# A change to a kernel

A Trainium2 kernel in Tile. Each change is traced through the code before it is run; then its result is given, and at the end why.

## The inputs

From the reference program:

~~~python
D_MODEL = 1024
BATCH = 1
SEQ = 256
DEPTH = 2
HEAD_DIM = 64
NSA_HEADS = 8
NSA_KV_HEADS = 2
NSA_GROUP = NSA_HEADS // NSA_KV_HEADS
MOBA_HEADS = 8
MIX_WIDTH = (NSA_HEADS + MOBA_HEADS) * HEAD_DIM
ROT_DIM = HEAD_DIM // 4
ROPE_THETA = 500000.0
CMP_LEN = 32
CMP_STRIDE = 16
CMP_HIDDEN = 256
SLC_BLOCK = 64
SLC_TOPN = 16
WINDOW = 512
MOBA_BLOCK = 256
MOBA_TOPK = 3
Q_BLOCK = 128
SLC_CHUNK = 128
MOBA_CHUNK = 32
D_FF = 2816
EPS = 1e-6
NEG = -1e30
FORCE_BONUS = 1e4
NSA_Q_COLS = NSA_HEADS * HEAD_DIM
NSA_KV_COLS = 3 * 2 * NSA_KV_HEADS * HEAD_DIM
NSA_GATE_COLS = NSA_HEADS * 3
MOBA_COLS = 3 * MOBA_HEADS * HEAD_DIM
IN_COLS = NSA_Q_COLS + NSA_KV_COLS + NSA_GATE_COLS + MOBA_COLS
A_HEADS = 8
IDX_HEADS = 4
IDX_DIM = 64
TOPK_MAX = 256
B_HEADS = 4
B_VDIM = 2 * HEAD_DIM
D_A = A_HEADS * HEAD_DIM
D_B = B_HEADS * B_VDIM
FFN_HIDDEN = -(-8 * D_MODEL // (3 * 256)) * 256
ROPE_THETA_2 = 10000.0
DENSE_Q_BLOCK = 128
SPARSE_Q_BLOCK = 32
POS_OFFSET_MAX = 4096
def setup_inputs(seed=0):
    out = dict(first_inputs(seed))
    for name, value in second_inputs(seed + 1).items():
        if name != "x":
            out[name + "_2"] = value
    return out
def setup_inputs(seed=0):
    import zlib
    import numpy as np
    out = dict(_drawn_inputs(seed))
    spreads = {}
    factors = {'pos_ck': 4.485,
     'norm_ffn2': 2.704,
     'a_q_norm_2': 8.0,
     'a_k_norm_2': 8.0,
     'idx_k_norm_2': 3.909,
     'b_q_norm_2': 6.398,
     'b_k_norm_2': 6.788,
     'b_subln_2': 3.718,
     'ffn_norm_2': 2.725}
    for name, (base, spread) in spreads.items():
        noise = np.random.default_rng([zlib.crc32(name.encode()), seed]).standard_normal(out[name].shape)
        drawn = base * np.exp(spread * noise) if base else spread * noise
        out[name] = __import__('jax').numpy.asarray(drawn.astype(out[name].dtype))
    for name, factor in factors.items():
        out[name] = (out[name] * factor).astype(out[name].dtype)
    return out
~~~

## The kernel

This version passes the check below. Parts that the changes do not touch are left out, as marked.

~~~python
import math
from contextlib import ExitStack, nullcontext
import concourse.bass as bass
import concourse.tile as tile
from concourse import mybir
from concourse._compat import with_exitstack
from concourse.masks import make_identity
F32 = mybir.dt.float32
F32R = mybir.dt.float32r
BF16 = mybir.dt.bfloat16
I32 = mybir.dt.int32
AF = mybir.ActivationFunctionType
# ... lines 13 to 18 stand in the diff
D = 1024
# ... lines 20 to 23 left out
NEG = -1e30
MARK = -3e30
GC = math.sqrt(2.0 / math.pi)
LAM_INIT = [0.8 - 0.6 * math.exp(-0.3 * l) for l in range(DEPTH)]
TWO_PI_PARTS = (6.28125, 0.0019340515136718750, 1.2554228305816650e-06, 6.9531186e-10)
class K:
    def __init__(self, ctx, tc, a, out, n_stage=99, first=0):
        self.ctx, self.tc, self.nc = ctx, tc, tc.nc
        self.a, self.out = a, out
        self.n_stage, self.first = n_stage, first
    def pools(self):
        ctx, tc = self.ctx, self.tc
        self.cp = ctx.enter_context(tc.tile_pool(name="cp", bufs=1))
        self.xp = ctx.enter_context(tc.tile_pool(name="xp", bufs=1))
        self.wp = ctx.enter_context(tc.tile_pool(name="wp", bufs=4))
        self.sp = ctx.enter_context(tc.tile_pool(name="sp", bufs=2))
        self.pp = ctx.enter_context(tc.tile_pool(name="pp", bufs=1, space=PSUM))
    def acc(self, shape=None):
        t = self.pp.tile([128, 512], F32, tag="acc", name="acc", bufs=4)
        return t
    def psS(self):
        return self.pp.tile([128, 512], F32, tag="S", name="psS", bufs=2)
    def psT(self):
        return self.pp.tile([128, 512], F32, tag="T", name="psT", bufs=1)
    def psO(self):
        return self.pp.tile([128, 512], F32, tag="O", name="psO", bufs=1)
# ... lines 50 to 52 left out
        nc, a, cp = self.nc, self.a, self.cp
        self.ident = cp.tile([128, 128], F32, name="ident")
# ... lines 55 to 61 left out
        self.rows = self.op.tile([64, 128], F32, name="rows")
# ... lines 63 to 74 left out
        nc, a, cp = self.nc, self.a, self.cp
# ... lines 76 to 99 left out
        nc, a, cp = self.nc, self.a, self.cp
        self.identb = cp.tile([128, 128], BF16, name="identb")
        nc.vector.tensor_copy(self.identb, self.ident)
        self.caus = cp.tile([128, 256], BF16, name="caus")
# ... lines 104 to 131 left out
        for til, fill in ((self.cmask, NEG), (self.cvalid, 0.0)):
# ... lines 133 to 139 left out
    def wraw(self, src, shape, pieces=1):
        t = self.wp.tile([128] + shape, F32, tag="raw", name="raw", bufs=3)
        if isinstance(src, list):
            for ps_, part in src:
                self.nc.sync.dma_start(t[ps_], part)
            return t
        n = shape[0] // pieces
        for i in range(pieces):
            ks = slice(i * n, (i + 1) * n)
            self.nc.sync.dma_start(t[:, ks], src[:, ks])
        return t
    def weights(self, src, shape, pieces=1):
        nc = self.nc
        with self.tc.high_priority(self.ahead) if self.ahead else nullcontext():
            raw = self.wraw(src, shape, pieces)
            hi = self.wp.tile([128] + shape, F32R, tag="hi", name="hi", bufs=4)
            lo = self.wp.tile([128] + shape, F32R, tag="lo", name="lo", bufs=4)
            n = shape[0] // 2
            for h in range(2):
                hs = slice(h * n, (h + 1) * n)
                self.last_w = (
                    nc.scalar.activation(hi[:, hs], raw[:, hs], AF.Copy),
                    nc.vector.tensor_tensor(lo[:, hs], raw[:, hs], hi[:, hs].bitcast(F32), op=ALU.subtract),
                )
                if h == 0:
                    self.first_w = self.last_w
        return hi, lo
    def rstd_of(self, ms, n, tag):
        nc = self.nc
        w = ms.shape[-1]
        v = self.small(w, tag + "v")
        nc.gpsimd.tensor_scalar(v, ms, 1.0 / n, EPS, op0=ALU.mult, op1=ALU.add)
        r = self.small(w, tag + "r")
        nc.gpsimd.tensor_tensor(r, v, self.neghalf[:, 0:w], op=ALU.pow)
        return r
# ... lines 175 to 178 left out
        self.last = mm(out, al, bh, start=False, stop=stop)
    def behind(self, ins):
        es = ExitStack()
# ... lines 182 to 184 left out
    def split(self, hi, lo, src):
        nc = self.nc
        nc.scalar.activation(hi, src, AF.Copy)
        nc.vector.tensor_tensor(lo, src, hi.bitcast(F32), op=ALU.subtract)
# ... lines 189 to 191 left out
    def to_residual(self, yh, yl, w, nk, scale, after, held=2, fill=False):
        nc = self.nc
        mm = nc.tensor.matmul
        nch = nk // 2
        accs = {}
        def part(c, hl, t, ns):
# ... lines 198 to 202 left out
            for j in range(2):
                k = 2 * c + j
                ah, al = yh(k)[:, ts_], yl(k)[:, ts_]
                for n in ns:
                    cs = slice(n * 512, (n + 1) * 512)
                    mm(accs[t, n], ah, hi[:, j, cs], start=k == 0, stop=False)
                    mm(accs[t, n], ah, lo[:, j, cs], start=False, stop=False)
                    yield 0.46
                for n in ns:
# ... lines 212 to 220 stand in the diff
                for c, hl in tail:
                    for _ in part(c, hl, t, (n,)):
# ... lines 223 to 226 left out
        def run(c, hl):
            if c < nch - held:
                for t in range(2):
                    yield from part(c, hl, t, (0, 1))
# ... lines 231 to 239 stand in the diff
        nc, tc = self.nc, self.tc
        xx = pr.xx
        self.n_ft = -1
        with tc.tile_pool(name="ffn", bufs=2) as fp:
# ... lines 244 to 265 left out
            def total(bank, name):
                low = fp.tile([128, S], F32, tag="low", name="low")
                nc.scalar.copy(low, bank[:, S : 2 * S])
                v = fp.tile([128, S], F32, tag=name, name=name, bufs=5)
                nc.vector.tensor_tensor(v, bank[:, 0:S], low, op=ALU.add)
                return v
            for c in range((NF + 3) // 4):
# ... lines 273 to 290 left out
                for j in range(n):
                    f = 4 * c + j
                    u = total(banks[j], "u")
                    nc.gpsimd.tensor_tensor(sgs[j], sgs[j], pr.rbc, op=ALU.mult)
                    hh = fp.tile([128, S], F32, name="hh")
# ... lines 296 to 314 stand in the diff
                for t in range(2):
                    ts_ = slice(t * 128, (t + 1) * 128)
                    for j in range(4):
                        k = 4 * h + j
                        self.mm3(
                            ps[t][:, 0:n], pr.xh[:, k, ts_], pr.xl[:, k, ts_], hl[h][0][:, j, :], hl[h][1][:, j, :],
                            start=k == 0, stop=k == KT - 1,
# ... lines 322 to 328 stand in the diff
            self.weights(
                w[h * 512 : (h + 1) * 512, c0 : c0 + n].rearrange("(k p) f -> p k f", p=128), [4, n]
# ... lines 331 to 342 left out
    def heads_T(self, dst, src, t, bank, scale=None):
        nc = self.nc
        ps = bank()
        for r in range(4):
            nc.tensor.transpose(ps[:, r * 128 : (r + 1) * 128], src[:, t, r * 128 : (r + 1) * 128], self.ident)
        o = dst[:, :, t * 128 : (t + 1) * 128]
        pv = ps.rearrange("p (r q) -> p r q", r=4)
        if t == 0:
            nc.scalar.activation(o, pv, AF.Copy, scale=1.0 if scale is None else scale)
        else:
            nc.vector.tensor_scalar(o, pv, 1.0 if scale is None else scale, None, op0=ALU.mult)
# ... lines 354 to 357 left out
        sm = pool.tile([128, 4], F32, name="sm", bufs=4)
# ... lines 359 to 376 left out
    def p_T(self, pool, p, n, k1):
        nc = self.nc
        k0 = self.psT()
        pt = pool.tile([128, n, 384], F32, tag="PT", name="PT", bufs=2)
        for i in range(n):
# ... lines 382 to 406 stand in the diff
            for i in range(2):
                nc.tensor.matmul(oo[i], v[i][0], pt[:, i, 0:256], start=start, stop=False)
# ... lines 409 to 428 stand in the diff
        t2 = pool.tile([128, 2, h, 16], F32, tag="r2", name="r2")
        cos = self.rope1[:, :, 0, None, :]
        sin = self.rope1[:, :, 1, None, :]
        nc.gpsimd.tensor_tensor(t1, src[:, :, :, 0:16], cos.to_broadcast([128, 2, h, 16]), op=ALU.mult)
# ... lines 433 to 439 left out
    def mixer(self, l, pr, after):
        nc, tc, a = self.nc, self.tc, self.a
        xh, xl = pr.xh, pr.xl
        w_in = a["w_in"][l]
        with tc.tile_pool(name="mix", bufs=1) as mp, ExitStack() as es:
# ... lines 445 to 454 left out
            kcb = mp.tile([128, 32], F32, name="kcb")
            vcb = mp.tile([128, 2, 128], F32, name="vcb")
            nc.gpsimd.memset(kcb, 0.0)
            nc.gpsimd.memset(vcb, 0.0)
            ps = self.proj(w_in, 512, 512, xh, xl)
            pr.finish()
# ... lines 461 to 467 stand in the diff
            cp = es.enter_context(tc.tile_pool(name="cmp", bufs=1))
            flats, kT = [], []
            comp = self.compress(cp, l, flats, kcb, vcb)
            blocks = self.cmp_blocks(cp, l, kv, flats)
            tok = {}
# ... lines 473 to 491 left out
                    m = tok[name] = mp.tile([128, 2, 512], F32, tag="tok", name=name, bufs=3)
# ... lines 493 to 558 left out
            fill = Fill([
                self.proj_item("kw", w_in, 1024, 280, pr, windows),
                self.proj_item("q", w_in, 0, 512, pr, queries),
                self.proj_item("mq", w_in, 1304, 512, pr, moba_in("mq", True)),
# ... lines 563 to 584 stand in the diff
            q = tok["q"]
            self.heads_T(qT, q, 0, self.psT, 0.125)
# ... lines 587 to 617 stand in the diff
    def cmp_blocks(self, mp, l, kv, flats):
# ... lines 619 to 652 left out
    def compress(self, mp, l, flats, kcb, vcb):
# ... lines 654 to 659 left out
        def fetch(h):
            return [
                self.wraw(a[n][l][h * 1024 : (h + 1) * 1024, :].rearrange("(j p) f -> p j f", p=128), [8, 256])
                for n in ("w_ck1", "w_cv1")
            ]
        ws = fetch(0)
# ... lines 666 to 673 stand in the diff
                            ps[gq : gq + 32, 0:256],
                            flats[i][:, 8 * h + j + u].rearrange("p g n -> p (g n)"),
# ... lines 676 to 684 stand in the diff
        ps = self.psS()
        for m in range(2):
            nc.tensor.matmul(
                ps[:, m * 64 : (m + 1) * 64], hs[:, m * 128 : (m + 1) * 128],
# ... lines 689 to 693 left out
        nc.vector.tensor_tensor(u, z, z, op=ALU.mult)
# ... lines 695 to 702 stand in the diff
# ... lines 703 to 729 left out
    def cmp_probs(self, mp, cp, qT, kcb, gt, tok):
# ... lines 731 to 738 left out
        e = cp.tile([128, 2, 8, 16], F32, tag="hs", name="e")
        ev = e.rearrange("p t h n -> p (t h) n")
        nc.vector.tensor_tensor(
            e, ps[:, 0:256].rearrange("p (t h n) -> p t h n", t=2, h=8),
            self.cmask[:, :, None, :].to_broadcast([128, 2, 8, 16]), op=ALU.add,
        )
        m = mp.tile([128, 16], F32, name="em")
# ... lines 746 to 751 stand in the diff
        c = mp.tile([128, 16], F32, name="ec")
        nc.vector.tensor_reduce(c, ev, axis=AX.X, op=ALU.add)
# ... lines 754 to 787 left out
        pr.rstd = self.small(2, "r12")
        nc.gpsimd.tensor_tensor(pr.rstd, r1, r2, op=ALU.mult)
    def angles(self):
        nc, cp, a = self.nc, self.cp, self.a
# ... lines 792 to 794 left out
        with self.tc.tile_pool(name="ang", bufs=1) as p:
            dv = self.dl.rearrange("p l (i u) d -> p (l i) u d", u=2)
            pr = p.tile([128, 4, 64], F32, name="pr")
            nc.vector.tensor_tensor(pr, dv[:, :, 0, :], dv[:, :, 1, :], op=ALU.mult)
            sm = p.tile([128, 4], F32, name="sm")
# ... lines 800 to 813 left out
            pos = p.tile([128, 2], F32, name="pos")
# ... lines 815 to 832 left out
            for u in range(2):
                nc.vector.tensor_scalar(cs[:, :, u, :], n, -2.0, 1.0, op0=ALU.mult, op1=ALU.add)
    def rope_full(self, pool, x, h, cos, sin, rstd=None, eng=None, out=None):
# ... lines 836 to 859 stand in the diff
        w_in = a["w_in_2"][l]
        with tc.tile_pool(name="hyb", bufs=1) as mp, ExitStack() as es:
            self.scratch = lambda: mp.tile([128, D], F32, tag="T4b", name="gfull", bufs=2)
            def tables(i):
                tab = mp.tile([128, 2, 2, 64], F32, name="tab", bufs=2)
# ... lines 865 to 880 left out
            def heads(name, i):
                def done(ps):
                    rstd = rms["r"]
                    ms = mp.tile([128, 2, 8], F32, name="ms", tag="ms", bufs=2)
                    dst = mp.tile([128, 2, 512], F32, tag="tok", name=name, bufs=4)
                    for t in range(2):
                        q = mp.tile([128, 8, 64], F32, tag="sq", name="sq")
# ... lines 888 to 903 stand in the diff
                    tok[name] = evac(ps, 512, "tok", 4)
                return done
            tok = {}
            tab = tables(2)
            ps = self.proj(w_in, 1536, 324, xh, xl)
            pr.finish()
# ... lines 910 to 931 stand in the diff
# ... lines 932 to 948 left out
            def index_scores():
                for t, o0, n in ((1, 0, 256), (0, 256, 128)):
                    o = sc[:, o0 : o0 + n]
                    for r in range(2):
# ... lines 953 to 958 left out
                        for j in range(2):
# ... lines 960 to 964 left out
                            else:
                                rl = mp.tile([128, 256], F32, name="rl", bufs=2)
                                nc.scalar.activation(rl[:, 0:n], ps[j][:, 0:n], AF.Relu)
                                nc.vector.scalar_tensor_tensor(
# ... lines 969 to 993 stand in the diff
# ... lines 994 to 996 left out
# ... lines 997 to 1009 stand in the diff
                        hi, lo = hl[h]
                        for j in range(4):
                            fs = slice(j * 128, (j + 1) * 128)
# ... lines 1013 to 1020 left out
                    for j in range(2):
                        z = d[:, 2 * j : 2 * j + 2, :]
                        nc.vector.tensor_tensor(
                            z, ps[j].rearrange("p (f s) -> p f s", f=2),
                            pr.rbc[:, None, :].to_broadcast([128, 2, S]), op=ALU.mult,
                        )
                        for u in range(2):
                            f = 8 * i + 4 * c + 2 * j + u
# ... lines 1029 to 1040 stand in the diff
                            fs = slice((2 * j + u) * 128, (2 * j + u + 1) * 128)
                            for k in range(4):
                                self.mm3(
                                    ps[:, u * S : (u + 1) * S], hi[:, k, fs], lo[:, k, fs], yh()[:, k, :], yl()[:, k, :],
                                    start=u == 0 and k == 0, stop=u == 1 and k == 3,
# ... lines 1046 to 1052 stand in the diff
                    mp, lambda: [(aqT[h, k, :], akT[h, k, :]) for h in hs],
                    lambda: [
                        [tok["av"][:, t, (2 * k + j) * 64 : (2 * k + j) * 64 + 64] for t in range(2)] for j in range(2)
# ... lines 1056 to 1059 left out
            def diff(h):
# ... lines 1061 to 1067 stand in the diff
                    for r, (c0, c1) in enumerate(((0, 256), (256, 384))):
                        p0, p1 = p[:, 0, c0:c1], p[:, 1, c0:c1]
                        nc.vector.tensor_scalar(p0, p0, c[:, 2 * r : 2 * r + 1], None, op0=ALU.mult)
# ... lines 1071 to 1080 stand in the diff
                    nc.tensor.matmul(o[:, 0:128], pt[:, 0:128], vh[0], start=True, stop=True)
                    nc.tensor.matmul(o[:, 128:256], pt[:, 128:256], vh[0], start=True, stop=False)
                    nc.tensor.matmul(o[:, 128:256], pt[:, 256:384], vh[1], start=False, stop=True)
                    if h == 0:
                        tok["yb"] = mp.tile([128, 2, 512], F32, tag="tok", name="yb", bufs=4)
                    for t in range(2):
# ... lines 1087 to 1089 left out
                        nc.scalar.activation(
# ... lines 1091 to 1106 stand in the diff
                for h in range(4):
                    nc.tensor.transpose(ps[:, h * 128 : (h + 1) * 128], yt[:, h, :], self.ident)
                pv = ps.rearrange("p (h q) -> p h q", h=4)
                hi = tok["ybh"][:, :, t * 128 : (t + 1) * 128]
# ... lines 1111 to 1125 left out
                    mh.append(mp.tile([128, 4, S], F32R, tag="tok", name="mh", bufs=4))
                    ml.append(mp.tile([128, 4, S], F32R, tag="tok", name="ml", bufs=4))
# ... lines 1128 to 1134 left out
                0.5, after, held=1, fill=True,
# ... lines 1136 to 1146 stand in the diff
                gate(1, 0, lambda: gate_b(0)),
                gate(1, 1, lambda: gate_b(1)),
                up(ub, 0, lambda: tok["ybh"], lambda: tok["ybl"], up_b),
                up(ub, 1, lambda: tok["ybh"], lambda: tok["ybl"], up_b),
                up(ua, 0, lambda: yah, lambda: yal, up_a),
                up(ua, 1, lambda: yah, lambda: yal, up_a),
# ... lines 1153 to 1185 stand in the diff
            out_end()
    def run(self):
# ... lines 1188 to 1192 left out
        st = []
# ... lines 1194 to 1204 left out
        st = st[self.first : self.n_stage]
# ... lines 1206 to 1209 left out
        def extra():
            with self.behind((self.last, *self.last_w)):
                self.more_consts()
                self.angles()
# ... lines 1214 to 1219 left out
        pr = prep(0)
# ... lines 1221 to 1231 left out
        if st[0][0] in (1, 3):
# ... lines 1233 to 1236 left out
        for i, (gi, l, fn) in enumerate(st):
# ... lines 1238 to 1254 left out
class Prep:
    def __init__(self, k, gain, fin):
        self.k, self.gain, self.fin = k, gain, fin
        self.xx = k.xp.tile([128, KT, 2, S], F32R, tag="xx", name="xx")
        self.xh, self.xl = self.xx[:, :, 0, :], self.xx[:, :, 1, :]
        self.sq = k.small(4, "sq")
# ... lines 1261 to 1304 left out
    def broadcast(self):
        k, nc = self.k, self.k.nc
        ps = k.psO()
        with k.tc.issue_after(k.last.ins):
            for t in range(2):
                nc.tensor.matmul(
                    ps[:, t * 128 : (t + 1) * 128], self.rstd[:, t : t + 1].to_broadcast([128, 128]),
                    k.ident, start=True, stop=True,
# ... lines 1313 to 1337 stand in the diff
        self.gen = None
        self.i += 1
        return True
    def us(self, t):
        self.debt += t
        while self.debt > 0 and self.step():
            pass
    def until(self, name):
        while name not in self.past:
            self.step()
        self.debt = 0.0
# ... lines 1349 to 1354 stand in the diff
_INS = [
    "x", "norm_ffn1", "w_ffn1_gate", "w_ffn1_up", "w_ffn1_down", "norm_mix", "w_in", "pos_ck", "w_ck1",
    "w_ck2", "pos_cv", "w_cv1", "w_cv2", "w_out", "norm_ffn2", "w_ffn2_gate", "w_ffn2_up", "w_ffn2_down",
# ... lines 1358 to 1361 left out
_OUTS = [((1, 256, 1024), "float32")]
# ... lines 1363 to 1368 left out
    tab = np.stack([np.concatenate([c, c], 1), np.concatenate([-s, s], 1)], 1)
# ... lines 1370 to 1388 left out
    shape, dtype = _OUTS[0]
# ... lines 1390 to 1394 left out
~~~

## The check

Each version is built for the chip and then run in the instruction-level simulator with its race detector on. The run must end, and the outputs must be finite and agree with the reference within bounds. A version can fail by a data race, a semaphore race, a deadlock, NaN or inf, wrong values, a read of memory that it has not written, or a refusal by the build. The simulator fills memory that was never written with NaN and refuses most reads of bytes that still belong to an earlier tile. Tile gives a tile its slot at its first write; tiles of one tag take their slots in the order in which the code first writes them, while other ready work may be reordered; a deadlock over slots is found when the kernel is built. The race detector takes semaphore waits and drains, with what follows from them, as order. Queue order serves between TensorE's matmuls and transposes, except in the row-tile case below; on another engine it does not order a compute instruction's write after an earlier compute instruction's read, whatever the distance. It also counts as data races, when nothing orders them, two engines on one PSUM bank and 32-partition quadrant, reads included; two matmuls from different row tiles of one tiling mode into one bank and quadrant; and two Pool instructions in which different Q7 cores both read or both write the same 16 partitions, the cores being counted from each operand's start partition. A wait on an engine's compute instruction covers its earlier compute instructions. Most reads of SBUF or PSUM bytes last written under another tensor's name are refused, padding included.

## Change 1, to the kernel above

~~~diff
--- before.py
+++ after.py
@@ -13,6 +13,7 @@
 ALU = mybir.AluOpType
 AX = mybir.AxisListType
 ENG = mybir.EngineType
+MANUAL = {ENG.PE, ENG.Activation, ENG.DVE, ENG.Pool}
 PSUM = bass.MemoryType.PSUM
 DEPTH = 2
 S = 256
@@ -212,9 +213,8 @@
                     cs = slice(n * 512, (n + 1) * 512)
                     mm(accs[t, n], al, hi[:, j, cs], start=False, stop=k == nk - 1)
                     yield 0.23
-        def fetch(c):
-            src = w(c) if callable(w) else w[c * 256 : (c + 1) * 256, :].rearrange("(j p) n -> p j n", p=128)
-            return self.weights(src, [2, D])
+        def rows(c):
+            return w(c) if callable(w) else w[c * 256 : (c + 1) * 256, :].rearrange("(j p) n -> p j n", p=128)
         tail = []
         def end():
             for t, n in after.order:
@@ -231,9 +231,11 @@
             else:
                 tail.append((c, hl))
         if fill:
-            return [(None, lambda c=c: fetch(c), lambda hl, c=c: run(c, hl), None) for c in range(nch)], end
+            return [
+                (None, [Chunk(self, rows(c), [2, D])], 16, lambda hl, c=c: run(c, hl[0]), None) for c in range(nch)
+            ], end
         for c in range(nch):
-            for _ in run(c, fetch(c)):
+            for _ in run(c, self.weights(rows(c), [2, D])):
                 pass
         end()
     def ffn(self, pr, wg, wu, wd, scale, after, start=None, load=None, extra=None):
@@ -296,19 +298,15 @@
                     nc.gpsimd.tensor_tensor(hh, sgs[j], u, op=ALU.mult)
                     self.split(gh[:, f, :], gl[:, f, :], hh)
                 if extra is not None and c == 2:
-                    with tc.high_priority(150):
-                        extra()
+                    extra()
             self.to_residual(
                 lambda k: gh[:, k, :], lambda k: gl[:, k, :], wd, NF, 0.5 * scale, after
             )
     def proj_item(self, name, w, c0, n, pr, done):
-        def fetch():
-            return [
-                self.weights(
-                    w[h * 512 : (h + 1) * 512, c0 : c0 + n].rearrange("(k p) f -> p k f", p=128), [4, n]
-                )
-                for h in range(2)
-            ]
+        chunks = [
+            Chunk(self, w[h * 512 : (h + 1) * 512, c0 : c0 + n].rearrange("(k p) f -> p k f", p=128), [4, n])
+            for h in range(2)
+        ]
         def run(hl):
             ps = [self.acc() for t in range(2)]
             for h in range(2):
@@ -322,7 +320,7 @@
                         )
                         yield 3 * (n / 2400 + 0.013)
             done(ps)
-        return name, fetch, run, None
+        return name, chunks, 16, run, None
     def proj(self, w, c0, n, xh, xl):
         ps = [self.acc() for t in range(2)]
         hl = [
@@ -382,25 +380,31 @@
             nc.tensor.transpose(k0[:, 256 * i : 256 * i + 128], p[:, i, 256:384], self.ident)
             nc.tensor.transpose(k0[:, 256 * i + 128 : 256 * i + 256], p[:, i, 0:128], self.ident)
         nc.scalar.copy(pt[:, :, 0:256], k0[:, 0 : 256 * n].rearrange("p (i q) -> p i q", i=n))
-        for i in range(n):
-            nc.tensor.transpose(k1[:, 128 * i : 128 * i + 128], p[:, i, 128:256], self.ident)
-        nc.vector.tensor_copy(pt[:, :, 256:384], k1[:, 0 : 128 * n].rearrange("p (i q) -> p i q", i=n))
-        return pt
+        def rest(k1):
+            for i in range(n):
+                nc.tensor.transpose(k1[:, 128 * i : 128 * i + 128], p[:, i, 128:256], self.ident)
+            nc.vector.tensor_copy(pt[:, :, 256:384], k1[:, 0 : 128 * n].rearrange("p (i q) -> p i q", i=n))
+        if k1 is None:
+            return pt, lambda: rest(self.psT())
+        rest(k1)
+        return pt, None
     def attend(self, pool, qk, vs, mask, coef, bank, end, start=True, stop=True):
         nc = self.nc
         st = {}
         def scores():
-            p, sm = self.scores_exp(pool, qk(), mask)
+            st["p"] = self.scores_exp(pool, qk(), mask)
+        def weigh():
+            p, sm = st["p"]
             c = coef(sm)
             for i in range(2):
                 nc.vector.tensor_scalar(p[:, i, 0:256], p[:, i, 0:256], c[:, i : i + 1], None, op0=ALU.mult)
-            nc.gpsimd.tensor_tensor(
+            nc.vector.tensor_tensor(
                 p[:, :, 256:384], p[:, :, 256:384], c[:, 2:4, None].to_broadcast([128, 2, 128]), op=ALU.mult
             )
-            st["p"] = p
         def turn():
             st["o"] = bank()
-            st["pt"] = self.p_T(pool, st["p"], 2, st["o"][:, 256:512] if start else self.acc())
+            st["pt"], rest = self.p_T(pool, st["p"][0], 2, st["o"][:, 256:512] if start else None)
+            return rest
         def values():
             o, pt, v = st["o"], st["pt"], vs()
             oo = [o[64 * i : 64 * i + 64, 0:256] for i in range(2)]
@@ -409,20 +413,34 @@
             for i in range(2):
                 nc.tensor.matmul(oo[i][:, 128:256], v[i][1], pt[:, i, 256:384], start=False, stop=stop)
             end(o)
-        return scores, turn, values
-    def pipeline(self, fill, slots, post, a, b, c):
-        slots[0][0]()
-        fill.us(3.5)
-        for n, (_, turn, values) in enumerate(slots):
-            if n + 1 < len(slots):
-                slots[n + 1][0]()
-            fill.us(a)
-            turn()
-            fill.us(b)
+        return scores, weigh, turn, values
+    def pipeline(self, fill, slots, post, f1, f2, f3):
+        for n in range(2):
+            slots[n][0]()
+            fill.tick(0.85)
+            fill.us(2.2)
+            slots[n][1]()
+        fill.us(0.6)
+        for n, (_, _, turn, values) in enumerate(slots):
+            rest = turn()
+            fill.tick(0.45 if rest else 0.65)
+            fill.us(f1)
+            if rest:
+                rest()
+                fill.tick(0.2)
+                fill.us(0.9)
             values()
+            fill.tick(0.65)
             if n in post:
                 post[n]()
-            fill.us(c)
+                fill.tick(0.45)
+            if n + 2 < len(slots):
+                slots[n + 2][0]()
+                fill.tick(0.85)
+            fill.us(f2 - 0.4 if rest else f2)
+            if n + 2 < len(slots):
+                slots[n + 2][1]()
+            fill.us(f3 - 0.5 if rest else f3)
     def rope_part(self, pool, dst, src, h):
         nc = self.nc
         t1 = pool.tile([128, 2, h, 16], F32, tag="r1", name="r1")
@@ -461,7 +479,6 @@
             rstd = pr.rstd
             kv = mp.tile([128, 2, 512], F32, name="kv")
             evac(ps, kv, 512)
-            es.enter_context(tc.manual_schedule(engines={ENG.PE}))
             kw = mp.tile([128, 2, 280], F32, name="kw")
             gt = mp.tile([128, 2, 24], F32, name="gt")
             gr = mp.tile([128, 2, 24], F32, name="gr")
@@ -563,22 +580,22 @@
                 self.proj_item("mk", w_in, 1816, 512, pr, moba_in("mk", True)),
                 self.proj_item("mv", w_in, 2328, 512, pr, moba_in("mv", False)),
             ] + out)
+            fill.prime()
+            es.enter_context(tc.manual_schedule(engines=MANUAL))
             rope2(kv[:, :, 256:384])
             next(blocks)
-            fill.us(3.0)
+            fill.us(2.5)
             next(blocks)
             fill.until("kw")
             next(blocks, None)
             next(comp)
-            fill.us(4.0)
-            next(comp)
-            fill.us(1.5)
+            fill.us(4.5)
             next(comp)
             fill.until("q")
             kt_ = keys()
             fill.us(0.7)
             next(kt_)
-            fill.us(1.0)
+            fill.us(0.7)
             next(kt_)
             qT, qrT, mq, mk = (mp.tile([128, 4, S], F32, tag="T4", name=n, bufs=4) for n in ("qT", "qrT", "mqT", "mkT"))
             fill.us(0.7)
@@ -587,31 +604,29 @@
             self.heads_T(qT, q, 1, self.psO, 0.125)
             q4 = q.rearrange("p t (h d) -> p t h d", h=8)
             self.rope_part(mp, q4, q4, 8)
-            next(comp)
-            fill.us(1.5)
+            fill.us(1.0)
             next(comp)
             next(comp)
+            fill.us(1.2)
+            next(comp)
+            fill.us(2.6)
+            next(comp, None)
+            self.heads_T(qrT, q, 0, self.psT, 0.125)
+            self.heads_T(qrT, q, 1, self.psO, 0.125)
             fill.us(1.0)
-            next(comp)
+            probs = self.cmp_probs(mp, cp, qT, kcb, gt, tok)
+            next(probs)
             fill.us(1.2)
-            self.heads_T(qrT, q, 0, self.psT, 0.125)
-            fill.us(1.2)
-            next(comp, None)
-            fill.us(0.5)
-            self.heads_T(qrT, q, 1, self.psO, 0.125)
-            fill.us(0.3)
-            probs = self.cmp_probs(mp, cp, qT, kcb, gt, tok)
-            fill.us(1.5)
             next(probs)
             slots = [nsa(r, i) for r in range(4) for i in (1, 2)] + [moba(k) for k in range(4)]
             post = {
                 0: lambda: next(probs, None),
-                1: lambda: self.heads_T(mq, tok["mq"], 0, self.psT, 0.125),
-                2: lambda: self.heads_T(mq, tok["mq"], 1, self.psT, 0.125),
-                5: lambda: self.heads_T(mk, tok["mk"], 0, self.psT),
-                6: lambda: self.heads_T(mk, tok["mk"], 1, self.psT),
+                2: lambda: self.heads_T(mq, tok["mq"], 0, self.psT, 0.125),
+                3: lambda: self.heads_T(mq, tok["mq"], 1, self.psT, 0.125),
+                4: lambda: self.heads_T(mk, tok["mk"], 0, self.psT),
+                5: lambda: self.heads_T(mk, tok["mk"], 1, self.psT),
             }
-            self.pipeline(fill, slots, post, 1.0, 1.2, 0.8)
+            self.pipeline(fill, slots, post, 1.3, 1.1, 0.8)
             fill.all()
             es.close()
             out_end()
@@ -666,8 +681,8 @@
         yield
         ps = self.psS()
         for h in range(2):
-            for i, w in enumerate(ws):
-                for j in range(0, 8, 2):
+            for j in range(0, 8, 2):
+                for i, w in enumerate(ws):
                     for u in range(2):
                         gq = 32 * (2 * i + u)
                         nc.tensor.matmul(
@@ -676,9 +691,9 @@
                             w[:, j + u, :], start=h == 0 and j == 0, stop=h == 1 and j == 6,
                             tile_position=(0, gq),
                         )
-                if h == 0 and i == 1:
-                    ws = fetch(1)
-                yield
+            if h == 0:
+                ws = fetch(1)
+            yield
         hs = mp.tile([128, 256], F32, tag="hs", name="hs")
         nc.vector.tensor_copy(hs, ps[:, 0:256])
         yield
@@ -695,8 +710,8 @@
         nc.vector.tensor_scalar(u, u, 0.044715, 1.0, op0=ALU.mult, op1=ALU.add)
         nc.vector.tensor_tensor(u, u, z, op=ALU.mult)
         nc.scalar.activation(u, u, AF.Tanh, scale=GC)
+        yield
         nc.vector.scalar_tensor_tensor(z, u, 1.0, z, op0=ALU.add, op1=ALU.mult)
-        yield
         zz = z.rearrange("p (m i n) -> p m i n", m=2, i=2)
         ps = self.psS()
         for g in range(2):
@@ -746,6 +761,7 @@
         nc.vector.tensor_reduce(m, ev, axis=AX.X, op=ALU.max)
         nc.vector.tensor_tensor(ev, ev, m[:, :, None].to_broadcast([128, 16, 16]), op=ALU.subtract)
         nc.scalar.activation(ev, ev, AF.Exp)
+        yield
         nc.vector.tensor_tensor(
             e, e, self.cvalid[:, :, None, :].to_broadcast([128, 2, 8, 16]), op=ALU.mult
         )
@@ -836,24 +852,25 @@
         nc = self.nc
         eng = eng or nc.gpsimd
         out = x if out is None else out
-        t1 = pool.tile([128, h, 64], F32, tag="ra", name="t1", bufs=1)
+        t1 = pool.tile([128, h, 64], F32, tag="ra", name="t1", bufs=2)
         t2 = pool.tile([128, h, 64], F32, tag="rb", name="t2", bufs=1)
-        eng.tensor_tensor(t1, x, cos[:, None, :].to_broadcast([128, h, 64]), op=ALU.mult)
-        nc.vector.tensor_tensor(
-            t2[:, :, 0:32], x[:, :, 32:64], sin[:, None, 0:32].to_broadcast([128, h, 32]), op=ALU.mult
-        )
-        nc.vector.tensor_tensor(
-            t2[:, :, 32:64], x[:, :, 0:32], sin[:, None, 32:64].to_broadcast([128, h, 32]), op=ALU.mult
-        )
-        if rstd is None:
-            eng.tensor_tensor(out, t1, t2, op=ALU.add)
-        else:
-            eng.tensor_tensor(t1, t1, t2, op=ALU.add)
-            w = out.shape[1]
-            if w > h:
-                t1 = t1.to_broadcast([128, w, 64])
-                rstd = rstd.to_broadcast([128, w])
-            nc.vector.tensor_tensor(out, t1, rstd[:, :, None].to_broadcast([128, w, 64]), op=ALU.mult)
+        def products():
+            eng.tensor_tensor(t1, x, cos[:, None, :].to_broadcast([128, h, 64]), op=ALU.mult)
+            nc.vector.tensor_tensor(
+                t2[:, :, 0:32], x[:, :, 32:64], sin[:, None, 0:32].to_broadcast([128, h, 32]), op=ALU.mult
+            )
+            nc.vector.tensor_tensor(
+                t2[:, :, 32:64], x[:, :, 0:32], sin[:, None, 32:64].to_broadcast([128, h, 32]), op=ALU.mult
+            )
+        def total():
+            eng.tensor_tensor(out if rstd is None else t1, t1, t2, op=ALU.add)
+        def norm():
+            if rstd is not None:
+                w, t, r = out.shape[1], t1, rstd()
+                if w > h:
+                    t, r = t1.to_broadcast([128, w, 64]), r.to_broadcast([128, w])
+                nc.vector.tensor_tensor(out, t, r[:, :, None].to_broadcast([128, w, 64]), op=ALU.mult)
+        return products, total, norm
     def hybrid(self, l, pr, after):
         nc, tc, a = self.nc, self.tc, self.a
         xh, xl = pr.xh, pr.xl
@@ -888,16 +905,21 @@
                         nc.scalar.activation(
                             q, ps[t].rearrange("p (h d) -> p h d", h=8), AF.Square, scale=rstd[:, t : t + 1]
                         )
-                        nc.vector.tensor_reduce(ms[:, t, :], q, axis=AX.X, op=ALU.add)
+                        fill.later(0.9 + 1.5 * t, lambda t=t, q=q: nc.vector.tensor_reduce(ms[:, t, :], q, axis=AX.X, op=ALU.add))
                         nc.scalar.activation(dst[:, t, :], ps[t], AF.Copy, scale=rstd[:, t : t + 1])
                     tab = tables(i)
-                    r = self.rstd_of(ms.rearrange("p t h -> p (t h)"), 64, "h")
+                    tok[name] = dst
+                    r = {}
+                    def root():
+                        r["r"] = self.rstd_of(ms.rearrange("p t h -> p (t h)"), 64, "h")
+                    fill.later(3.2, root)
                     for t in range(2):
-                        self.rope_full(
+                        steps = self.rope_full(
                             mp, dst[:, t, :].rearrange("p (h d) -> p h d", h=8), 8,
-                            tab[:, 0, t], tab[:, 1, t], r[:, 8 * t : 8 * t + 8],
+                            tab[:, 0, t], tab[:, 1, t], lambda t=t: r["r"][:, 8 * t : 8 * t + 8],
                         )
-                    tok[name] = dst
+                        for d, f in zip(((1.2, 2.8, 6.8), (3.6, 5.2, 8.0))[t], steps):
+                            fill.later(d, f)
                 return done
             def values(name):
                 def done(ps):
@@ -910,22 +932,21 @@
             rms["r"] = pr.rstd
             ix = evac(ps, 324, "ix")
             pr.broadcast()
-            es.enter_context(tc.manual_schedule(engines={ENG.PE}))
             ikd = mp.tile([128, 2, 2, 64], F32, name="ikd")
             iks = mp.tile([128, 2, 64], F32, tag="sq", name="iks")
             ims = mp.tile([128, 2], F32, name="ims")
             nc.gpsimd.tensor_tensor(iks, ix[:, :, 256:320], ix[:, :, 256:320], op=ALU.mult)
             nc.vector.tensor_reduce(ims, iks, axis=AX.X, op=ALU.add)
             ir = self.rstd_of(ims, 64, "h")
-            for t in range(2):
-                self.rope_full(
+            def index_rope(t):
+                for f in self.rope_full(
                     mp, ix[:, t, 0:256].rearrange("p (h d) -> p h d", h=4), 4, self.cos2[:, t], self.sin2[:, t],
                     eng=nc.vector,
-                )
-                self.rope_full(
+                ) + self.rope_full(
                     mp, ix[:, t, 256:320].rearrange("p (h d) -> p h d", h=1), 1,
-                    tab[:, 0, t], tab[:, 1, t], ir[:, t : t + 1], eng=nc.vector, out=ikd[:, t],
-                )
+                    tab[:, 0, t], tab[:, 1, t], lambda: ir[:, t : t + 1], eng=nc.vector, out=ikd[:, t],
+                ):
+                    f()
             iT = mp.tile([128, 4, S], F32, tag="mb", name="iT", bufs=2)
             iqT, ikT = iT[:, 0:2, :], iT[:, 2, :]
             def index_T():
@@ -969,25 +990,29 @@
                                     o, rl[:, 0:n], iw[:, t, h : h + 1], o, op0=ALU.mult, op1=ALU.add
                                 )
                         yield
-            def index_top():
+            def index_top(gap):
+                tasks = []
                 for o0, n in ((0, 256), (256, 128)):
                     o = sc[:, o0 : o0 + n]
-                    dg = o[:, n - 128 : n]
-                    nc.gpsimd.affine_select(
-                        out=dg, in_=dg, compare_op=ALU.is_ge, fill=NEG, base=0,
-                        pattern=[[-1, 128]], channel_multiplier=1,
-                    )
-                    for i in range(8):
+                    so = sm[:, o0 : o0 + n]
+                    def first(dg=o[:, n - 128 : n]):
+                        nc.gpsimd.affine_select(
+                            out=dg, in_=dg, compare_op=ALU.is_ge, fill=NEG, base=0,
+                            pattern=[[-1, 128]], channel_multiplier=1,
+                        )
+                    def eight(o=o):
                         m8 = mp.tile([128, 8], F32, name="m8", bufs=2)
                         nc.vector.max(out=m8, in_=o)
                         nc.vector.match_replace(out=o, in_to_replace=m8, in_values=o, imm_value=MARK)
-                    so = sm[:, o0 : o0 + n]
-                    nc.vector.tensor_scalar(so, o, -2e30, NEG, op0=ALU.is_gt, op1=ALU.mult)
-                    dg = so[:, n - 128 : n]
-                    nc.gpsimd.affine_select(
-                        out=dg, in_=dg, compare_op=ALU.is_ge, fill=NEG, base=0,
-                        pattern=[[-1, 128]], channel_multiplier=1,
-                    )
+                    def last(o=o, so=so, dg=so[:, n - 128 : n]):
+                        nc.vector.tensor_scalar(so, o, -2e30, NEG, op0=ALU.is_gt, op1=ALU.mult)
+                        nc.gpsimd.affine_select(
+                            out=dg, in_=dg, compare_op=ALU.is_ge, fill=NEG, base=0,
+                            pattern=[[-1, 128]], channel_multiplier=1,
+                        )
+                    tasks += [first, lambda: None, lambda: None] + 8 * [eight] + [last]
+                for i, f in enumerate(tasks):
+                    fill.later(gap * i, f)
             yah = mp.tile([128, 4, S], F32R, name="yah")
             yal = mp.tile([128, 4, S], F32R, name="yal")
             def plain(sm_):
@@ -997,13 +1022,10 @@
             ma = mp.tile([128, 8, S], F32, name="ma")
             def gate(i, c, dst):
                 c0 = 3396 + 1024 * i + 512 * c
-                def fetch():
-                    return [
-                        self.weights(
-                            w_in[h * 512 : (h + 1) * 512, c0 : c0 + 512].rearrange("(k p) f -> p k f", p=128), [4, 512]
-                        )
-                        for h in range(2)
-                    ]
+                chunks = [
+                    Chunk(self, w_in[h * 512 : (h + 1) * 512, c0 : c0 + 512].rearrange("(k p) f -> p k f", p=128), [4, 512])
+                    for h in range(2)
+                ]
                 def run(hl):
                     ps = [self.acc() for j in range(2)]
                     for h in range(2):
@@ -1029,12 +1051,11 @@
                             nc.scalar.activation(
                                 z[:, u, :], z[:, u, :], AF.Tanh, scale=0.5, bias=self.hbias[:, l, f : f + 1]
                             )
-                return None, fetch, run, None
+                return f"g{i}{c}", chunks, 32, run, None
             def up(w, c, yh, yl, done):
-                def fetch():
-                    return self.weights(w[:, c * 512 : (c + 1) * 512].rearrange("(k p) f -> p k f", p=128), [4, 512])
+                chunks = [Chunk(self, w[:, c * 512 : (c + 1) * 512].rearrange("(k p) f -> p k f", p=128), [4, 512])]
                 def run(hl):
-                    hi, lo = hl
+                    hi, lo = hl[0]
                     for j in range(2):
                         ps = self.acc()
                         for u in range(2):
@@ -1046,7 +1067,7 @@
                                 )
                                 yield 0.36
                         done(4 * c + 2 * j, ps.rearrange("p (f s) -> p f s", f=2))
-                return None, fetch, run, None
+                return None, chunks, 16, run, None
             def sparse(k):
                 hs = [slice(64 * j, 64 * j + 64) for j in range(2)]
                 return self.attend(
@@ -1061,7 +1082,9 @@
                 st = {}
                 def scores():
                     qk = [(bqT[64 * j : 64 * j + 64, h, :], bkT[64 * j : 64 * j + 64, h, :]) for j in range(2)]
-                    p, smb = self.scores_exp(mp, qk, self.caus)
+                    st["p"] = self.scores_exp(mp, qk, self.caus)
+                def weigh():
+                    p, smb = st["p"]
                     c = plain(smb)
                     cv = c.rearrange("p (t j) -> p t j", t=2)
                     nc.vector.tensor_scalar(cv[:, :, 1], cv[:, :, 1], self.nlam[:, l : l + 1], None, op0=ALU.mult)
@@ -1071,10 +1094,9 @@
                         nc.vector.scalar_tensor_tensor(
                             p0, p1, c[:, 2 * r + 1 : 2 * r + 2], p0, op0=ALU.mult, op1=ALU.add
                         )
-                    st["p"] = p
                 def turn():
                     st["o"] = self.psO()
-                    st["pt"] = self.p_T(mp, st["p"], 1, st["o"][:, 256:512])[:, 0, :]
+                    st["pt"] = self.p_T(mp, st["p"][0], 1, st["o"][:, 256:512])[0][:, 0, :]
                 def vals():
                     o, pt = st["o"], st["pt"]
                     vh = [tok["bv"][:, t, h * 128 : (h + 1) * 128] for t in range(2)]
@@ -1091,16 +1113,18 @@
                             junk, o[:, t * 128 : (t + 1) * 128], AF.Square,
                             accum_out=yss[:, 4 * t + h : 4 * t + h + 1],
                         )
-                return scores, turn, vals
+                return scores, weigh, turn, vals
             def norm_y():
                 yr = self.rstd_of(yss, 128, "h")
                 for n in ("ybh", "ybl"):
                     tok[n] = mp.tile([128, 4, S], F32R, tag="T4b", name=n, bufs=2)
-                for t in range(2):
+                def scale(t):
                     yt = tok["yb"][:, t, :].rearrange("p (h e) -> p h e", h=4)
                     nc.vector.tensor_tensor(
                         yt, yt, yr[:, 4 * t : 4 * t + 4, None].to_broadcast([128, 4, 128]), op=ALU.mult
                     )
+                for t in range(2):
+                    fill.later(5.0 + 3.0 * t, lambda t=t: scale(t))
             def y_T(t):
                 yt = tok["yb"][:, t, :].rearrange("p (h e) -> p h e", h=4)
                 ps = self.psT()
@@ -1136,11 +1160,11 @@
             )
             ua, ub = a["w_up_a_2"][l], a["w_up_b_2"][l]
             fill = Fill([
+                self.proj_item("xb", w_in, 1860, 512, pr, heads("xb", 3)),
+                self.proj_item("xc", w_in, 2372, 512, pr, heads("xc", 4)),
+                gate(0, 0, lambda: ma[:, 0:4, :]),
                 self.proj_item("xa", w_in, 0, 512, pr, heads("xa", 0)),
                 self.proj_item("xk", w_in, 512, 512, pr, heads("xk", 1)),
-                gate(0, 0, lambda: ma[:, 0:4, :]),
-                self.proj_item("xb", w_in, 1860, 512, pr, heads("xb", 3)),
-                self.proj_item("xc", w_in, 2372, 512, pr, heads("xc", 4)),
                 self.proj_item("bv", w_in, 2884, 512, pr, values("bv")),
                 self.proj_item("av", w_in, 1024, 512, pr, values("av")),
                 gate(0, 1, lambda: ma[:, 4:8, :]),
@@ -1153,33 +1177,40 @@
             ] + out)
             aqT, akT = (mp.tile([128, 4, S], F32, tag="T4a", name=n, bufs=2) for n in ("aqT", "akT"))
             bqT, bkT = (mp.tile([128, 4, S], F32, tag="T4b", name=n, bufs=2) for n in ("bqT", "bkT"))
-            fill.until("xa")
+            fill.prime()
+            es.enter_context(tc.manual_schedule(engines=MANUAL))
+            fill.later(2.5, lambda: index_rope(0))
+            fill.later(6.0, lambda: index_rope(1))
+            fill.until("xb")
             index_T()
-            fill.us(2.5)
+            fill.tick(0.65)
+            fill.us(2.0)
             for _ in index_scores():
+                fill.tick(0.35)
                 fill.us(1.6)
-            fill.until("xk")
-            fill.us(8.0)
-            self.heads_T(aqT, tok["xa"], 0, self.psT, 0.125)
-            self.heads_T(aqT, tok["xa"], 1, self.psO, 0.125)
-            fill.until("xb")
-            self.heads_T(akT, tok["xk"], 0, self.psT)
-            self.heads_T(akT, tok["xk"], 1, self.psO)
+            index_top(1.5)
             fill.until("xc")
-            fill.us(5.0)
+            fill.us(1.0)
             self.heads_T(bqT, tok["xb"], 0, self.psT, 0.125)
             self.heads_T(bqT, tok["xb"], 1, self.psO, 0.125)
-            fill.until("bv")
+            fill.until("g00")
             fill.us(2.0)
             self.heads_T(bkT, tok["xc"], 0, self.psT)
             self.heads_T(bkT, tok["xc"], 1, self.psO)
-            index_top()
-            fill.us(1.2)
+            fill.until("xk")
+            fill.us(1.0)
+            self.heads_T(aqT, tok["xa"], 0, self.psT, 0.125)
+            self.heads_T(aqT, tok["xa"], 1, self.psO, 0.125)
+            fill.until("bv")
+            fill.us(0.5)
+            self.heads_T(akT, tok["xk"], 0, self.psT)
+            self.heads_T(akT, tok["xk"], 1, self.psO)
             slots = [diff(h) for h in range(4)] + [sparse(k) for k in range(4)]
-            self.pipeline(fill, slots, {3: norm_y}, 1.2, 1.2, 1.2)
+            self.pipeline(fill, slots, {3: norm_y}, 1.3, 1.3, 1.3)
             fill.us(2.0)
             for t in range(2):
                 y_T(t)
+                fill.tick(0.45)
                 fill.us(1.2)
             fill.all()
             es.close()
@@ -1313,25 +1344,65 @@
                 )
         self.rbc = k.sp.tile([128, S], F32, tag="rbc", name="rbc", bufs=1)
         nc.vector.tensor_copy(self.rbc, ps[:, 0:S])
+class Chunk:
+    def __init__(self, k, src, shape):
+        self.k, self.src, self.shape, self.raw = k, src, shape, None
+    def ask(self):
+        if self.raw is None:
+            self.raw = self.k.wraw(self.src, self.shape)
+    def half(self, h):
+        k, nc = self.k, self.k.nc
+        if h == 0:
+            self.hi = k.wp.tile([128] + self.shape, F32R, tag="hi", name="hi", bufs=4)
+            self.lo = k.wp.tile([128] + self.shape, F32R, tag="lo", name="lo", bufs=4)
+        n = self.shape[0] // 2
+        hs = slice(h * n, (h + 1) * n)
+        nc.scalar.activation(self.hi[:, hs], self.raw[:, hs], AF.Copy)
+        nc.vector.tensor_tensor(self.lo[:, hs], self.raw[:, hs], self.hi[:, hs].bitcast(F32), op=ALU.subtract)
 class Fill:
     def __init__(self, items):
-        self.items, self.got = list(items), {}
-        self.i, self.gen, self.debt, self.past = 0, None, 0.0, set()
-    def fetch(self, i):
-        if i < len(self.items) and i not in self.got:
-            self.got[i] = self.items[i][1]()
+        self.items = list(items)
+        self.halves = [(c, h) for it in self.items for c in it[1] for h in range(2)]
+        self.upto = [0]
+        for it in self.items:
+            self.upto.append(self.upto[-1] + 2 * len(it[1]))
+        self.pos, self.now, self.debt = 0, 0.0, 0.0
+        self.i, self.gen, self.n, self.past, self.tasks = 0, None, 0, set(), []
+    def split(self, upto):
+        while self.pos < min(upto, len(self.halves)):
+            for c, _ in self.halves[self.pos : self.pos + 6]:
+                c.ask()
+            c, h = self.halves[self.pos]
+            c.half(h)
+            self.pos += 1
+    def prime(self):
+        self.split(self.upto[1])
+    def later(self, t, fn):
+        self.tasks.append((self.now + t, len(self.tasks), fn))
+    def tick(self, t):
+        self.now += t
+        while True:
+            due = sorted(x for x in self.tasks if x[0] <= self.now and x[2] is not None)
+            if not due:
+                return
+            self.tasks[due[0][1]] = (due[0][0], due[0][1], None)
+            due[0][2]()
     def step(self):
+        if self.i == len(self.items):
+            return False
+        name, chunks, steps, run, done = self.items[self.i]
         if self.gen is None:
-            if self.i == len(self.items):
-                return False
-            self.fetch(self.i)
-            self.fetch(self.i + 1)
-            self.gen = self.items[self.i][2](self.got[self.i])
+            self.split(self.upto[self.i + 1])
+            self.gen, self.n = run([(c.hi, c.lo) for c in chunks]), 0
         t = next(self.gen, None)
         if t is not None:
+            self.n += 1
             self.debt -= t
+            if self.i + 1 < len(self.items):
+                a, b = self.upto[self.i + 1 : self.i + 3]
+                self.split(a + int((b - a) * min(1.0, self.n / steps)))
+            self.tick(t)
             return True
-        name, _, _, done = self.items[self.i]
         if done is not None:
             done()
         self.past.add(name)
@@ -1349,6 +1420,7 @@
     def all(self):
         while self.step():
             pass
+        self.tick(1e9)
 @with_exitstack
 def block_kernel(ctx: ExitStack, tc: tile.TileContext, a, out, n_stage=99, first=0):
     K(ctx, tc, a, out, n_stage, first).run()
~~~

### Trace

1. Hunks, in order.
- `MANUAL`: names four engines.
- `to_residual`: builds one `Chunk` per 256 rows.
- `ffn`: drops a priority scope.
- `proj_item`: builds two chunks.
- `p_T`/`attend`/`pipeline`: splits out `weigh`, runs scores two slots ahead, and takes the accumulating half's second transposes from tag "T" instead of "acc".
- `mixer`: makes all four engines manual, with a new order.
- `compress`: i/j swapped, fewer yields, `fetch(1)` moved.
- `cmp_probs`: one more yield.
- `rope_full`: three closures, tag "ra" at 2 buffers.
- `hybrid`: deferred tasks on tags sq, ra, rb, ms, tab, tok.
- `Chunk`/`Fill`: tags raw (3), hi and lo (4).

2. Generator counts. The old `comp` was called 7 times plus one `next(comp, None)`. Its yields were the fetch, four in the matmul loops, hs, and the one after the GELU combine, which is 7. The new yields are the fetch, h=0, h=1, hs and Tanh, which is 5. The new calls are 5 plus a final `next(comp, None)`. Closed. `cmp_probs` gains one yield and one `next(probs)` before the slots, so the same work precedes them.

3. Could `raw` with 3 slots lock the chunks alone? `split` asks for `halves[pos:pos+6]`. At an odd pos this touches four chunks. At pos 1 it asks kw0, kw1, q0 and q1, and q1's DMA waits for kw0's second half, emitted right after. That half needs only kw0's raw and its hi/lo. Closed.

4. Do `hi`/`lo` with 4 slots lock? An item's chunks are split while the item before runs, so they need the slots of the item before that, whose matmuls are earlier on TensorE. In the mixer's tail, `held=1` keeps one one-chunk pair and nothing follows. Closed.

5. Raw beside `compress` is the sharper question.
- Number the chunks kw=c0,c1; q=c2,c3; mq=c4,c5; mk=c6,c7.
- After `fill.until("kw")`, pos is 8 and c4, c5, c6 hold the slots. `next(comp)` then asks W0a and W0b.
- `fill.us(4.5)` at 0.679 a step gives 7 steps, so only c4's first half is split.
- The second `next(comp)` emits the h=0 matmuls and asks W1a and W1b. TensorE waits for W0.
- `until("q")` then emits c4's second half at n=8 and c5's halves at n=12 and n=16, before the item's `done`. Their hi slots come from c0 and c1, whose matmuls are earlier. No ACT or DVE instruction printed there needs compress output. W0a and W0b therefore land.

6. Does W1 need c6? After q come `us(0.7)` three times and `us(1.0)`, which is 3.1, or 5 mq steps. Only c6's first half is split before h=1 and the `hs` copy. If W1 needed c6's slot, DVE would wait behind `hs` for ever. But a tile takes a free slot at its first write, and h=0 frees W0a's and W0b's slots. W1 takes those, c6 keeps the third, and c7 and c8 are asked after W1. It closes, with no slot spare.

7. Does filler reach output rows before attention writes them?
- mq, mk and mv cost 48 × 0.679 = 32.59. Each untailed `to_residual` chunk costs 4 × 1.38 = 5.52. So c=1 starts at 38.11 and reaches k=3 once the budget exceeds 39.49.
- The budget after q is 2.1 + 1.0 + 1.2 + 2.6 + 1.0 + 1.2 = 9.1. The opening adds 5.0. Each slot adds 3.2, because 0.9 is taken back as 0.4 + 0.5.
- At slot 7's `values()` it is 14.1 + 22.4 + 1.3 + 0.9 = 38.7, below 39.49. The k=2 rows belong to r=2, finished at slot 5. Rows 6 and 7 are in the tail; c=2 starts at 43.63 and reaches k=5 at 45.01, against 41.0 at slot 8's `values()`, which writes row 4, and 44.2 at slot 9's, which writes row 5. Closed, by 0.8.

8. The mixer's transposes: mq is transposed after slots 2 and 3, when the budget exceeds 20, against 10.9 for the item. mk is transposed after slots 4 and 5, at 28 or more, against 21.7. MoBA's first scores come after slot 6. mv is needed at slot 8. All are written earlier.

9. `rest` takes a second "T" bank with one buffer. Its transposes wait for `nc.scalar.copy` of `k0`, emitted in `turn` before the filler, so ACT reaches it first. The output's four acc banks no longer compete with `p_T`.

10. Tag "sq" has one buffer and `reduce` is deferred by 0.9. `Square` for t=1 on ACT waits for `tensor_reduce` of t=0 on DVE. If a `lo` subtraction stood between them on DVE, it would wait for its `hi` behind that Square, and both queues would stop.
- After xb: `tick(0.65)`, then one xc step of 0.679 fires the reduction. `int(4*1/16)` is 0, so there is no split.
- After xc: `us(1.0)` runs gate steps. With the gate yield at about 0.36 (its line is left out), the third passes 0.9, and `int(4*3/32)` is 0.
- After xa and xk: two steps give 1.36, and the next split is at n=4.
- The following item was already split at n=16. `index_T`'s body is left out. It stands between Square and the reduction, so its copies cannot be checked.

11. Rope tags. t=0 runs products at 1.2, total at 2.8, norm at 6.8; t=1 at 3.6, 5.2 and 8.0. The single "rb" is read at 2.8 before its rewrite at 3.6. "ra" holds two. `root` at 3.2 precedes both norms and follows both reductions (0.9, 2.4). The next item lasts over 10, so each `heads_T` follows the norms. `index_rope` at 2.5 and 6.0 ends within xb's 10.9. `tables` with 2 buffers: the third load waits for index rope, emitted earlier.

12. `index_top` spreads 24 tasks over 34.5. Before sparse scores come the rest of xc, gate g00, xa, xk and bv, over 40. The mask is written before its read. `tok` with 4: bv takes xb's slot after its transposes, yb xc's, av xa's.

13. `up(ub)` reads `ybh`. After bv the filler is av 10.9 plus three gates of about 11.5, near 45. Budget until the last `y_T` is 0.5 + 5.0 + 31.2 + 2.0 + 1.2 = 39.9. `norm_y` comes after slot 3 and its two scales, at 5 and 8, fire well before. Closed.

14. `compress` swaps loops only across separate quadrants (`gq`); per group, j still runs 0 to 6. The PSUM page of the Trainium skill clears `has_written` by bank and quadrant, so the groups stay apart. The moved multiply is legal on VectorE in SBUF. "ra" grows 2 KiB; the total cannot be formed.

15. Scores two ahead: slot n+2 writes `p` after slot n's transposes are issued, so two copies suffice, though the buffer count is left out.

16. Weighing: no printed line gives a fault. The riskiest accesses are Square into the one-buffer "sq", closed by `tick` firing before any `half`, and W1's raw slots, closed by h=0 freeing W0's. The main remaining risk is a slot deadlock through left-out lines. The forecast is a pass.

Verdict before the run: it passes the check (chance of passing: 73 in 100).

### Result

The version passed the check. It also gave the right result on a Trainium2 chip.

## Why change 1 passed

A near version deadlocked:

~~~text
DeadlockException: Deadlock detected!
Tile acc_3067 (needed by I-3075, InstMatmult from kernel.py::384) is waiting for a slot of tag 'acc' (without tag= or offset=, a tile's tag is its name) of pool 'pp' (bufs=4); all of that tag's slots are held by acc_3002, acc_3003, acc_3054, acc_3055.
If the tiles on a line above must be live at the same time, raise bufs= for their tag or give some of them another tag.
  line 1454, in kernel: with _tile.TileContext(nc) as tc:
~~~

From that version to this one (the hunks that bear on the fault; 4 others are left out):

~~~diff
--- before.py
+++ after.py
@@ -381,8 +381,12 @@
             nc.tensor.transpose(k0[:, 256 * i + 128 : 256 * i + 256], p[:, i, 0:128], self.ident)
         nc.scalar.copy(pt[:, :, 0:256], k0[:, 0 : 256 * n].rearrange("p (i q) -> p i q", i=n))
-        for i in range(n):
-            nc.tensor.transpose(k1[:, 128 * i : 128 * i + 128], p[:, i, 128:256], self.ident)
-        nc.vector.tensor_copy(pt[:, :, 256:384], k1[:, 0 : 128 * n].rearrange("p (i q) -> p i q", i=n))
-        return pt
+        def rest(k1):
+            for i in range(n):
+                nc.tensor.transpose(k1[:, 128 * i : 128 * i + 128], p[:, i, 128:256], self.ident)
+            nc.vector.tensor_copy(pt[:, :, 256:384], k1[:, 0 : 128 * n].rearrange("p (i q) -> p i q", i=n))
+        if k1 is None:
+            return pt, lambda: rest(self.psT())
+        rest(k1)
+        return pt, None
     def attend(self, pool, qk, vs, mask, coef, bank, end, start=True, stop=True):
         nc = self.nc
@@ -400,5 +404,6 @@
         def turn():
             st["o"] = bank()
-            st["pt"] = self.p_T(pool, st["p"][0], 2, st["o"][:, 256:512] if start else self.acc())
+            st["pt"], rest = self.p_T(pool, st["p"][0], 2, st["o"][:, 256:512] if start else None)
+            return rest
         def values():
             o, pt, v = st["o"], st["pt"], vs()
@@ -418,7 +423,11 @@
         fill.us(0.6)
         for n, (_, _, turn, values) in enumerate(slots):
-            turn()
-            fill.tick(0.65)
+            rest = turn()
+            fill.tick(0.45 if rest else 0.65)
             fill.us(f1)
+            if rest:
+                rest()
+                fill.tick(0.2)
+                fill.us(0.9)
             values()
             fill.tick(0.65)
~~~

The weak place is tag "acc": four buffers, shared by filler projections, output accumulators and, before, the second transposes of an accumulating half. The line that keeps it right is `self.p_T(pool, st["p"][0], 2, st["o"][:, 256:512] if start else None)` with `rest(self.psT())`. For their bank those transposes wait only for `nc.scalar.copy` of `k0`.

The near version passed `self.acc()` there. The message has an `InstMatmult` at `kernel.py::384` needing a fifth acc while `acc_3002`, `acc_3003`, `acc_3054`, `acc_3055` hold all four. These are likely the two pairs of `to_residual`, t=0 and t=1, held until its tail; the message does not name their owners, and the allocating lines are left out.

The count fits. Three items cost 32.59 and t=0 of the first output chunk 2.76, so t=1 opens at 35.35. With the budgets of change 1 slot 7 turns at 9.1 + 5.0 + 22.4 = 36.5, after that point; the near version's budgets are not all printed and are taken to be the same. The accumulators' remaining matmuls stand behind the transpose on TensorE, so no slot is freed.

The kernel before the change used `self.acc()` too. There slot 7 turned at 9.6 + 3.5 + 21.0 + 1.0 = 35.1, just before t=1 opened. The deciding rule, four slots per tag, comes from the code and the message.

The trace in hindsight. Step 9 decided it: "The output's four acc banks no longer compete with p_T". It did not count that slot 7's turn, at 36.5, falls after the fourth bank opens at 35.35, so it saw the removed conflict without seeing that the new budgets made it fatal.

Steps 10 and 13 rested on a guessed gate yield of about 0.36, step 10 also on the unseen body of `index_T`, and step 15 on an unseen buffer count for `p`. The pass settles the doubts about slot deadlocks in steps 3 to 6 and 10 for this build; the separate chip run gave the right result.

To carry over. When filler is moved earlier around attention slots, count at each TensorE allocation how many accumulators of that tag the filler already holds until its end, and give the transpose scratch a tag whose release is issued before it.
